# A change to a kernel

A Trainium2 kernel in Tile. Each change is traced through the code before it is run; then its result is given, and at the end why.

## The inputs

From the reference program:

~~~python
D_MODEL = 1024
BATCH = 1
SEQ = 256
DEPTH = 2
CTX_LEN = 256
GRID_W = 64
EPS = 1e-6
A_HEADS = 4
A_QK = 128
A_V = 256
A_WIDTH = A_HEADS * A_V
A_CHUNK = 64
F_BIAS_LO = 3.0
F_BIAS_HI = 6.0
B_HEADS = 8
B_QK = 64
B_V = 128
B_WIDTH = B_HEADS * B_V
B_QBLOCK = 128
ROPE_AXIS_DIM = B_QK // 2
ROPE_THETA = 10000.0
C_GROUPS = 4
C_GROUP_DIM = 256
C_WIDTH = C_GROUPS * C_GROUP_DIM
N_BRANCH = 3
COL_SIZES = (
    A_HEADS * A_QK, A_HEADS * A_QK, A_WIDTH, 4 * A_HEADS, A_WIDTH, A_WIDTH,
    B_HEADS * 2 * B_QK, B_HEADS * 2 * B_QK, B_WIDTH, B_WIDTH,
    C_WIDTH, C_WIDTH,
    N_BRANCH * D_MODEL,
)
D_IN = 2 * A_HEADS * A_QK + 3 * A_WIDTH + 4 * A_HEADS + 4 * B_HEADS * B_QK + 2 * B_WIDTH + 2 * C_WIDTH + N_BRANCH * D_MODEL
HEAD_DIM = 64
MEM_LEN = 256
Q_BLOCK = 128
NEG = -1e30
A_HEADS_2 = 8
A_KV_HEADS = 2
B_KV_HEADS = 2
B_WINDOW = 128
C_HEADS = 8
C_Q_RANK = 256
C_KV_RANK = 128
C_NOPE = 64
C_ROPE = 32
C_V = 64
D_HEADS = 8
D_WIN_R = 8
D_WIN_C = 16
X_HEADS = 4
def setup_inputs(seed=0):
    out = dict(first_inputs(seed))
    for name, value in second_inputs(seed + 1).items():
        if name != "x":
            out[name + "_2"] = value
    return out
def setup_inputs(seed=0):
    import zlib
    import numpy as np
    out = dict(_drawn_inputs(seed))
    spreads = {}
    factors = {'norm_w': 7.103,
     'a_norm_w': 8.0,
     'q_norm_w': 8.0,
     'k_norm_w': 8.0,
     'lambda_q1': 6.69,
     'lambda_k1': 5.162,
     'lambda_q2': 5.05,
     'lambda_k2': 6.487,
     'subln_w': 8.0,
     'g_mix_2': 3.146,
     'g_qa_2': 8.0,
     'g_ka_2': 8.0,
     'sink_b_2': 64.0,
     'g_cq_2': 8.0,
     'g_ckv_2': 8.0,
     'rpb_d_2': 4.803,
     'g_xq_2': 7.324,
     'g_mem_2': 4.435,
     'g_ffn_2': 3.16}
    for name, (base, spread) in spreads.items():
        noise = np.random.default_rng([zlib.crc32(name.encode()), seed]).standard_normal(out[name].shape)
        drawn = base * np.exp(spread * noise) if base else spread * noise
        out[name] = jnp.asarray(drawn.astype(out[name].dtype))
    for name, factor in factors.items():
        out[name] = (out[name] * factor).astype(out[name].dtype)
    return out
~~~

## The kernel

This version passes the check below. Parts that the changes do not touch are left out, as marked.

~~~python
import math
import numpy as np
import concourse.bass as bass
from concourse import mybir
F32 = mybir.dt.float32
F32R = mybir.dt.float32r
I32 = mybir.dt.int32
AF = mybir.ActivationFunctionType
ALU = mybir.AluOpType
AX = mybir.AxisListType
PSUM = bass.MemoryType.PSUM
DRAM = bass.MemoryType.DRAM
P = 128
S = 256
D = 1024
KT = D // P
DEPTH = 2
GRID_W = 64
EPS = 1e-6
THETA = 10000.0
NEG = -1e30
D_FF = 2816
NF = D_FF // P
CW = 1024
UNIT = 516
# ... lines 26 to 33 stand in the diff
GATES_B = [[2] * 8, [2] * 8]
GATES_C = [[0] * 4, [0] * 4]
def _offsets(sizes):
    out, at = {}, 0
# ... lines 38 to 42 left out
CST_2 = [
    ("r1_c", 128), ("r1_s", 128), ("r2_c", 128), ("r2_s", 128),
    ("rc_c", 64), ("rc_s", 64),
    ("win", 512), ("col", 256),
]
CST, N_CST = _offsets([("ident", 128)] + CST_1 + CST_2)
CUT_1 = (CST["mfwd"][0], CST["rope_s"][1])
CUT_2 = (CST["r1_c"][0], CST["col"][1])
DFT, N_DFT = _offsets([("f1", 516), ("cs", 512), ("ns", 256)])
VEC, N_VEC = _offsets(
# ... lines 53 to 57 left out
    + [(f"g_mem{l}", 8) for l in range(2)] + [(f"g_ffn{l}", 8) for l in range(2)]
# ... lines 59 to 61 left out
def _constants():
# ... lines 63 to 88 left out
    a1 = ang(pos, 64)
# ... lines 90 to 94 left out
    win = np.where(np.abs(pos[:, None] - pos[None, :]) <= 128, 0.0, NEG)
    put("win", tok(win))
    cc = np.arange(GRID_W)
    c0 = np.clip(cc - 8, 0, GRID_W - 16)
# ... lines 99 to 106 left out
    cn, sn, ns = co[:128].copy(), si[:128].copy(), -si[:128]
# ... lines 108 to 117 left out
def _flip_group(base, g):
    return np.concatenate([base + 256 * g + np.arange(128), base + 256 * g + 255 - np.arange(128)])
class Stream:
    def __init__(self):
        self.pieces = []
    def add(self, arr, l, k0, nk, cols):
        self.pieces.append((arr, l, k0, nk, np.asarray(cols)))
        return len(self.pieces) - 1
def _fill(pieces, inputs):
    w = np.zeros((len(pieces), P, CW), np.float32)
    for n, (arr, l, k0, nk, cols) in enumerate(pieces):
        a = np.asarray(inputs[arr])
        a = a[l] if l is not None else a
        rows = a[k0 * P:(k0 + nk) * P]
        if arr == "w_c_out":
            src = np.concatenate([_flip_group(0, g) for g in range(4)])
            rows = a[src][k0 * P:(k0 + nk) * P]
        lo = cols[0]
        if np.array_equal(cols, np.arange(lo, lo + len(cols))):
            t = rows[:, lo:lo + len(cols)]
        else:
            t = np.where(cols[None, :] >= 0, rows[:, np.maximum(cols, 0)], np.float32(0))
# ... lines 140 to 142 left out
def interleave(*parts):
    parts = list(parts)
    while parts:
        parts = [p for p in parts if next(p, parts) is not parts]
class Build:
# ... lines 148 to 154 stand in the diff
    def sb(self, tag, shape, dt=F32, bufs=1):
        return self.base.tile(shape, dt, tag=tag, name=self.name(tag), bufs=bufs)
    def u(self, tag, shape=None, dt=F32):
        return self.pool.tile(shape or [P, 512], dt, tag=tag, name=self.name(tag), bufs=self.bufs[tag])
# ... lines 159 to 161 left out
        return self.ps.tile([P, 512], F32, tag=tag, name=self.name(tag), bufs=self.banks[tag])
    def small(self, tag, shape, bufs=4):
        return self.base.tile(shape, F32, tag=tag, name=self.name(tag), bufs=bufs)
    def weights(self, arr, l, k0, nk, cols):
        n = self.stream.add(arr, l, k0, nk, cols)
        width = nk * len(cols)
        raw = self.sb("w_raw", [P, CW], F32, bufs=WEIGHTS["raw"])[:, :width]
        self.nc.sync.dma_start(raw, self.io["wstream"][n, :, :width])
        return self.split_weights(raw, len(cols))
    def split_weights(self, raw, c):
        nc = self.nc
        h, lo = (self.sb("w_" + t, [P, CW], F32R, bufs=WEIGHTS[t])[:, :raw.shape[-1]] for t in ("high", "low"))
        self.n_split += 1
        eng = nc.gpsimd if self.pool_every and self.n_split % self.pool_every == 0 else nc.vector
        n = raw.shape[-1]
        na = n // TUNE["ca"]
        nb = n if eng is nc.gpsimd else n // TUNE["cb"]
        for i in range(0, n, na):
            nc.scalar.copy(h[:, i:i + na], raw[:, i:i + na])
        for i in range(0, n, nb):
            ins = eng.tensor_tensor(lo[:, i:i + nb], raw[:, i:i + nb], h[:, i:i + nb].bitcast(F32), op=ALU.subtract)
# ... lines 183 to 193 left out
    def split(self, h, lo, src, scale=None):
        nc = self.nc
        if scale is None:
            nc.scalar.copy(h, src)
            nc.vector.tensor_tensor(lo, src, h.bitcast(F32), op=ALU.subtract)
        else:
            nc.scalar.activation(h, src, AF.Copy, scale=scale)
            nc.vector.scalar_tensor_tensor(lo, src, scale, h.bitcast(F32), op0=ALU.mult, op1=ALU.subtract)
# ... lines 202 to 223 left out
    def feat(self, w, j, act, t0, tn, nk=KT, k0=0, out=None, first=True, last=True, bank="mm"):
# ... lines 225 to 234 left out
        at = 0
# ... lines 236 to 241 left out
    def rsqrt(self, tag, out, ss, scale, eps=EPS):
# ... lines 243 to 245 left out
        nc.vector.tensor_scalar(v, ss, scale, eps, op0=ALU.mult, op1=ALU.add)
# ... lines 247 to 259 left out
    def rstd_cols(self, acc, tn, dim, tag="rstd", by=1.0):
        if TUNE["hp"]:
            with self.tc.high_priority(TUNE["hp"]):
                return self.rstd_cols_(acc, tn, dim, tag, by)
        return self.rstd_cols_(acc, tn, dim, tag, by)
    def rstd_cols_(self, acc, tn, dim, tag="rstd", by=1.0):
        nc = self.nc
        nt = tn // P
        ps = self.bank("tp")
# ... lines 269 to 273 left out
    def rows(self, r, nt):
        nc = self.nc
        out = self.bank("tp")
        for t in range(nt):
            dg = self.small("diag", [P, P], bufs=2)
            ins = nc.vector.tensor_scalar(dg, self.ident, r[:, t:t + 1], None, op0=ALU.mult)
            nc.tensor.matmul(out[:, t * P:(t + 1) * P], self.ones, dg, start=True, stop=True)
        if TUNE["win"] and self.second: self.chains[-1:] = [(ins, self.n_split)]
        return out[:, :nt * P]
    def rstd_rows(self, acc, tn, dim, tag="rstd", by=1.0):
        return self.rows(self.rstd_cols(acc, tn, dim, tag, by), tn // P)
    def vec(self, name, j=None):
        lo, hi = VEC[name]
        return self.vecs[:, lo:hi] if j is None else self.vecs[:, lo + j:lo + j + 1]
    def cst(self, name):
        lo, hi = CST[name]
        base = CUT_1[0] if hi <= CUT_1[1] else CUT_2[0]
        return self.consts[:, lo - base:hi - base]
    def square_sum(self, acc, src, first, tag, on_pool=False):
        nc = self.nc
        if first:
            nc.scalar.activation(acc, src, AF.Square)
        else:
            t = self.u(tag)[:, :src.shape[-1]]
            nc.scalar.activation(t, src, AF.Square)
            (nc.gpsimd if on_pool else nc.vector).tensor_tensor(acc, acc, t, op=ALU.add)
    def norm_gain(self, h, x, rb, gain, tag):
        nc = self.nc
        tn = rb.shape[-1]
        for k in range(len(gain)):
            t = self.u(tag)[:, :tn]
            nc.vector.scalar_tensor_tensor(t, x[:, k], gain[k], rb, op0=ALU.mult, op1=ALU.mult)
            self.split(h[0][:, k, :tn], h[1][:, k, :tn], t)
    def run(self):
        tc, nc = self.tc, self.nc
        with tc.tile_pool(name="sbuf", bufs=1) as base, \
                tc.tile_pool(name="dram", bufs=1, space=DRAM) as dram:
            self.base, self.dram = base, dram
            self.vecs = self.sb("vecs", [P, N_VEC])
            nc.scalar.dma_start(self.vecs, self.io["vecs"])
            self.ident = self.sb("ident", [P, P])
            nc.scalar.dma_start(self.ident, self.io["consts"][:, :P])
            self.ones = self.sb("ones", [P, P])
            nc.vector.memset(self.ones, 1.0)
            self.acc = self.sb("acc", [P, 512])
            with tc.block(schedule_with_timeline_sim=True):
                with tc.tile_pool(name="first", bufs=1, reuse_waits="tile") as self.pool, \
                        tc.tile_pool(name="psum", bufs=1, space=PSUM) as self.ps:
                    self.bufs, self.banks = FIRST, BANKS
                    self.make_zeroed(4)
# ... lines 324 to 330 stand in the diff
                self.bufs, self.banks = SECOND, BANKS_2
                self.second = True
                self.make_zeroed(4)
                self.load_consts(CUT_2, self.pool, "consts")
# ... lines 335 to 341 left out
    def load_consts(self, cut, pool, tag):
        t = pool.tile([P, KT * S], F32, tag=tag, name=self.name("consts"), bufs=1)
        self.consts, self.spare = t[:, :cut[1] - cut[0]], t[:, cut[1] - cut[0]:]
        self.nc.sync.dma_start(self.consts, self.io["consts"][:, cut[0]:cut[1]])
# ... lines 346 to 352 left out
    def start(self):
        nc = self.nc
        loads = []
        xc = self.xc = self.big()
        for g in range(3):
            loads.append(self.load_group(0, g))
            if g < 2:
                nc.sync.dma_start(xc[:, 4 * g:4 * g + 4], self.io["xT"][:, 4 * g:4 * g + 4])
        cv = self.vec("c")
        e = self.small("silu_e", [P, 16], bufs=1)
        nc.scalar.activation(e, cv, AF.Exp, scale=-1.0)
# ... lines 364 to 366 left out
        nc.vector.tensor_tensor(sc, cv, e, op=ALU.mult)
        self.sc4 = self.sb("sc4", [P, KT, 4], F32R)
# ... lines 369 to 382 stand in the diff
            self.nc.sync.dma_start(mem[i], self.io["memT"][:, 2 * i:2 * i + 2])
        return mem
    def load_group(self, l, g):
        n = [self.stream.add("w_ada", l, 2 * q, 2, _cols(512 * g, 512)) for q in range(4)][0]
        t = self.big().rearrange("p k c -> p (k c)").rearrange("p (n c) -> p n c", n=4)
        for q in range(4):
            self.nc.sync.dma_start(t[:, q], self.io["wstream"][n + q])
        return t
    def ada_group(self, l, groups):
        for g in groups:
            self.ada_product(l, g)
    def ada_product(self, l, g, loaded=None):
        nc = self.nc
        ps = self.mm()[:4, :]
        for q in range(4):
            if loaded is None:
                w = self.weights("w_ada", l, 2 * q, 2, _cols(512 * g, 512))
            else:
                w = self.split_weights(loaded[:, q], 512)
            for k in range(2):
                nc.tensor.matmul(ps, self.sc4[:, 2 * q + k], w[0][:, k], start=(q == 0 and k == 0), stop=False)
                nc.tensor.matmul(ps, self.sc4[:, 2 * q + k], w[1][:, k], start=False, stop=(q == 3 and k == 1))
        row = self.u("y")[:4]
        nc.scalar.copy(row, ps)
        pt = self.bank("tp")[:, :16]
        for j in range(4):
            nc.tensor.transpose(pt[:, 4 * j:4 * j + 4], row[:, j * P:(j + 1) * P], self.ident[:4, :4])
        t = self.small("ada", [P, 16])
        nc.vector.tensor_copy(t, pt)
        tv = t.rearrange("p (j s u) -> p j s u", s=2, u=2)
        out = self.ada[l][:, 4 * g:4 * g + 4]
        nc.vector.tensor_tensor(out, tv[:, :, :, 0], tv[:, :, :, 1], op=ALU.add)
    def ada_finish(self, l, lo, hi):
        nc = self.nc
        a = self.ada[l]
        b0 = VEC[f"b_ada{l}"][0]
        for s in range(2):
            nc.vector.tensor_tensor(a[:, lo:hi, s], a[:, lo:hi, s], self.vecs[:, b0 + lo:b0 + hi], op=ALU.add)
            if lo == 0:
# ... lines 422 to 448 stand in the diff
        kd = self.dram.tile([2, P, 4 * S], F32, tag=f"kd{l}", name=f"kd{l}")
        vd = self.dram.tile([2, P, 1024], F32, tag=f"vd{l}", name=f"vd{l}")
        rb = self.u("h")[:, :S]
        nc.scalar.copy(rb, self.rows(self.mem_r, 2))
        for h in range(4):
            w = self.weights("w_xkv_2", l, 0, KT, _cols(P * h, P))
            ps = self.mm()[:, :S]
            for k in range(KT):
                self.mm3(ps, (w[0][:, k], w[1][:, k]), (hm[k][:, 0], hm[k][:, 1]), k == 0, k == KT - 1)
            t = self.u("g")[:, :S]
            nc.vector.tensor_tensor(t, ps, rb, op=ALU.mult)
            kh, kl = self.u("k", dt=F32R)[:, :S], self.u("k", dt=F32R)[:, :S]
            self.split(kh, kl, t)
            nc.scalar.dma_start(kd[0, :, h * S:(h + 1) * S], kh.bitcast(F32))
            nc.scalar.dma_start(kd[1, :, h * S:(h + 1) * S], kl.bitcast(F32))
            yield
        pss = [self.mm(), self.mm()]
        for q in range(4):
            w = self.weights("w_xkv_2", l, 2 * q, 2, _cols(512, 512))
            for t in range(2):
                for k in range(2):
                    sl = slice(t * P, (t + 1) * P)
                    self.mm3(pss[t], (hm[2 * q + k][:, 0, sl], hm[2 * q + k][:, 1, sl]), (w[0][:, k], w[1][:, k]),
                             q == 0 and k == 0, q == 3 and k == 1)
            yield
        for t in range(2):
            vh, vl = self.u("q", dt=F32R), self.u("q", dt=F32R)
            self.split(vh, vl, pss[t], scale=self.mem_r[:, t:t + 1])
            nc.scalar.dma_start(vd[0, :, t * 512:(t + 1) * 512], vh.bitcast(F32))
            nc.scalar.dma_start(vd[1, :, t * 512:(t + 1) * 512], vl.bitcast(F32))
        self.spill = kd, vd
    def memory_now(self, l):
        nc = self.nc
        hm = self.pool.tile([P, 2, KT, S], F32R, tag="h", name=self.name("h"), bufs=1)
        for i in range(4):
            raw = self.u("load", [P, 2, S])
            nc.sync.dma_start(raw, self.io["memT"][:, 2 * i:2 * i + 2])
            for j in range(2):
                k = 2 * i + j
                self.split(hm[:, 0, k], hm[:, 1, k], raw[:, j], scale=self.vec(f"g_mem{l}", k))
        hm = hm[:, 0], hm[:, 1]
        rb = self.mem_rb
        kt, vt = ([[self.u("act", dt=F32R) for _ in range(2)] for _ in range(2)] for _ in range(2))
        for hd in range(4):
            w = self.weights("w_xkv_2", l, 0, KT, _cols(P * hd, P))
            ps = self.feat(w, 0, hm, 0, S)
            t = self.u("t")[:, :S]
            nc.vector.tensor_tensor(t, ps, rb, op=ALU.mult)
            sl = slice((hd % 2) * S, (hd % 2 + 1) * S)
            self.split(kt[0][hd // 2][:, sl], kt[1][hd // 2][:, sl], t)
        pss = self.tok_wide("w_xkv_2", l, hm, _cols(512, 512))
        for t in range(2):
            self.split(vt[0][t], vt[1][t], pss[t], scale=self.mem_r[:, t:t + 1])
        self.kv = kt, vt
    def memory_back(self):
        kt, vt = [], []
        for i in range(2):
            for dst, src in ((kt, self.spill[0]), (vt, self.spill[1])):
                tiles = [self.u("act", dt=F32R) for _ in range(2)]
                for j in range(2):
                    self.nc.sync.dma_start(tiles[j].bitcast(F32), src[i, :, 512 * j:512 * (j + 1)])
                dst.append(tiles)
        self.kv = kt, vt
# ... lines 512 to 525 stand in the diff
            t = self.u("s")
            (nc.gpsimd if TUNE["hn"] & 1 and (k % 2 or TUNE["hn"] & 4) else nc.vector).tensor_tensor(t, xc[:, k], rbs, op=ALU.mult)
            for s, sl in ((1, slice(0, S)), (0, slice(S, 512))):
                if TUNE["hn"] & 2 and s:
                    nc.vector.tensor_scalar(t[:, sl], t[:, sl], a[:, 8 + k, s:s + 1], a[:, k, s:s + 1], op0=ALU.mult, op1=ALU.add)
                else:
                    nc.scalar.activation(t[:, sl], t[:, sl], AF.Identity, scale=a[:, 8 + k, s:s + 1], bias=a[:, k, s:s + 1])
            self.split(h[0][:, k], h[1][:, k], t)
            yield
        self.h = h
    def hybrid(self, l):
        self.l, self.last = l, l == DEPTH - 1
        last = self.last
        self.t0, self.tn = (S, S) if last else (0, 512)
        self.q0 = 2 if last else 0
# ... lines 541 to 547 stand in the diff
        for hd in range(4):
            q, k, vh, vl = proj
            sc = self.a_scores(q, k)
            gate = [self.gate_pair(A_O + P * f, A_Z + P * f) for f in (2 * hd, 2 * hd + 1)]
            if hd == 0:
                self.b_setup()
            hs = self.a_values(hd, sc, vh, vl)
            if hd < 3:
# ... lines 556 to 569 stand in the diff
                self.b_head(2 * pair + u, y, st)
                self.merge_gates(GATES_B[l][2 * pair + u])
            if l == 0:
# ... lines 573 to 592 stand in the diff
    def gates(self):
        nc, l = self.nc, self.l
        cols = np.full(P, -1)
# ... lines 596 to 599 left out
        ps = self.feat(w, 0, self.h, 0, 512)
        rows = self.u("s")
        nc.vector.tensor_scalar(rows, ps, self.vec(f"b_if{l}"), None, op0=ALU.add)
        pt = self.bank("tp")
        for t in range(4):
            nc.tensor.transpose(pt[:, t * P:(t + 1) * P], rows[:, t * P:(t + 1) * P], self.ident)
# ... lines 606 to 612 left out
        na, th, z, z2, pz, num, lf, lh, ll, ii = (new() for _ in range(10))
        nc.vector.tensor_copy(ii, g[:, :, :, 0])
        nc.vector.tensor_copy(lf, f)
        fl = lambda t: t.rearrange("p a b c -> p (a b c)")
        na, th, z, z2, pz, num, lf, lh, ll, ii = map(fl, (na, th, z, z2, pz, num, lf, lh, ll, ii))
        nc.vector.scalar_tensor_tensor(na, lf, -1.0, lf, op0=ALU.mult, op1=ALU.max)
        nc.scalar.activation(th, na, AF.Tanh, scale=0.5)
# ... lines 620 to 687 left out
        t0, tn = self.t0, self.tn
        w = self.weights("w_in", l, 0, KT, _cols(A_Q + P * hd, P))
        ps = self.feat(w, 0, h, t0, tn)
# ... lines 691 to 693 left out
        ps = self.feat(w, 0, h, 0, 512)
# ... lines 695 to 767 left out
    def a_finish(self, hd, hs, gate, y):
        nc, l, t0, tn = self.nc, self.l, self.t0, self.tn
        ss = self.small("a_ss", [P, 4])
# ... lines 771 to 778 left out
        for j in range(2):
# ... lines 780 to 787 left out
            self.split(y[0][:, f, :tn], y[1][:, f, :tn], yt)
    def silu2(self, cols):
        nc = self.nc
        w = self.weights("w_in", self.l, 0, KT, cols)
        pz = self.feat(w, 0, self.h, self.t0, self.tn)
        t = self.u("g")[:, :self.tn]
        nc.scalar.activation(t, pz, AF.Tanh, scale=0.5)
        nc.vector.scalar_tensor_tensor(t, t, 1.0, pz, op0=ALU.add, op1=ALU.mult)
        return t
    def gate_pair(self, co, cz):
        nc = self.nc
        z = self.silu2(_cols(cz, P))
# ... lines 800 to 802 left out
        nc.scalar.activation(t, po, AF.Tanh, scale=0.5)
        nc.vector.scalar_tensor_tensor(z, t, 1.0, z, op0=ALU.add, op1=ALU.mult)
        return z
    def merge_gates(self, n):
        for _ in range(n):
            self.merge_gate(self.n_gate // KT, self.n_gate % KT)
            self.n_gate += 1
    def merge_gate(self, b, m):
        nc, l, tn = self.nc, self.l, self.tn
        w = self.weights("w_in", l, 0, KT, _cols(M_G + D * b + P * m, P))
        pg = self.feat(w, 0, self.h, self.t0, tn)
        t = self.u("y")[:, :tn]
        nc.scalar.activation(t, pg, AF.Tanh, scale=0.5)
# ... lines 816 to 822 stand in the diff
            po = self.feat(w, 0, self.y, 0, tn)
            t = self.u("w" if m < 6 else "s")[:, :tn]
            nc.sync.dma_start(t, self.gates_out[b, m])
            nc.vector.scalar_tensor_tensor(t, t, 1.0, po, op0=ALU.add, op1=ALU.mult)
            if b > 0:
                prev = self.u("load", [P, UNIT])[:, :tn]
# ... lines 829 to 832 left out
            else:
                self.ysum.append(t)
    def out_proj(self):
        nc, l, tn = self.nc, self.l, self.tn
        y = self.new_y()
        for k in range(KT):
            self.split(y[0][:, k, :tn], y[1][:, k, :tn], self.ysum[k])
        a = self.ada[l]
        if self.last:
            xres = self.xc[:, :, S:]
            xn = self.sb("xres", [P, KT, S])
            acc = self.acc[:, :S]
        else:
            xn = self.big()
        for m in range(KT):
            w = self.weights("w_out", l, 0, KT, _cols(P * m, P))
            po = self.feat(w, 0, y, 0, tn)
            if self.last:
                nc.vector.scalar_tensor_tensor(xn[:, m], po, a[:, 16 + m, 0:1], xres[:, m], op0=ALU.mult, op1=ALU.add)
# ... lines 852 to 897 left out
    def b_norm(self, j, pair, t_from):
        nc, l = self.nc, self.l
        raw = {}
        ss = self.small("b_ss", [P, 2, 8])
        for tp, ps in self.b_proj((B_Q, B_K)[j], pair, t_from):
            raw[tp] = self.u("s")
            nc.scalar.copy(raw[tp], ps.rearrange("p t c -> p (t c)"))
            sq = self.u("y")
# ... lines 906 to 909 left out
        by = 1.0 if j else 64.0
# ... lines 911 to 929 left out
        (nc.gpsimd if TUNE["brope"] else nc.vector).tensor_tensor(x4, x4, c4, op=ALU.mult)
        nc.vector.tensor_tensor(rot, rot, x, op=ALU.add)
        raw[1] = rot
# ... lines 933 to 937 left out
        for tp, ps in self.b_proj(B_V, pair, 0):
# ... lines 939 to 961 left out
    def b_head(self, hd, y, st):
        nc, l, h, last = self.nc, self.l, self.h, self.last
        t0, tn = self.t0, self.tn
# ... lines 965 to 967 left out
        for stream in range(2):
# ... lines 969 to 972 left out
            for qi in range(2):
# ... lines 974 to 977 left out
                sm = self.small("b_sm", [P, 2])
                if nk == 2 and TUNE["one"]:
                    both = self.bank("sc").rearrange("p (u c) -> p u c", u=2)
                for m in range(2):
                    ps = both[:, m] if nk == 2 and TUNE["one"] else self.bank("mm" if (TUNE["bb"] & 1 and hd % 2 and m) or (TUNE["bb"] & 2 and hd >= 6 and m) or (TUNE["bb"] & 4 and hd == 7) else "sc")[:, :nk * P]
                    self.mm_stacked(ps, qs[m][:, qsl], tuple(x[:, :nk * P] for x in ks[m]))
                    nc.vector.reduce_max(mx[:, m:m + 1], ps, axis=AX.X, negate=True)
                    nc.scalar.activation(p[m], ps, AF.Exp, bias=mx[:, m:m + 1], accum_out=sm[:, m:m + 1])
                nc.vector.reciprocal(sm, sm)
                nc.vector.tensor_tensor(sm[:, 1:2], sm[:, 1:2], self.neg_lam, op=ALU.mult)
                self.scale_by(TUNE["bps"], 1, p[1], sm[:, 1:2])
                nc.vector.scalar_tensor_tensor(p[0], p[0], sm[:, 0:1], p[1], op0=ALU.mult, op1=ALU.add)
# ... lines 990 to 992 left out
                for sp in range(nk // 2):
                    sv = pt[:, sp * 256:(sp + 1) * 256].rearrange("p (s c) -> p s c", s=2)
                    self.split(wt[0][sp][:, :, qi * P:(qi + 1) * P], wt[1][sp][:, :, qi * P:(qi + 1) * P], sv)
            c = slice((hd % 2) * P, (hd % 2) * P + P)
# ... lines 997 to 999 left out
        z = self.silu2(_cols(B_Z + P * hd, P))
        sq = self.u("e")[:, :tn]
        nc.scalar.activation(sq, po[:, t0:], AF.Square)
        rb = self.rstd_rows(sq, tn, 128, "b_rs")
        nc.vector.scalar_tensor_tensor(z, po[:, t0:], self.sub_w, z, op0=ALU.mult, op1=ALU.mult)
        nc.vector.tensor_tensor(z, z, rb, op=ALU.mult)
        self.split(y[0][:, hd, :tn], y[1][:, hd, :tn], z)
    def c_project(self, g):
        nc, ns = self.nc, self.tn // S
        u = []
# ... lines 1010 to 1029 stand in the diff
            nc.scalar.dma_start(raw, self.io["dft"][:, lo:hi])
            dft[nm] = tuple(self.u("v", [P, UNIT], F32R)[:, :hi - lo] for _ in range(2))
            self.split(*dft[nm], raw)
        f1 = [x.rearrange("p (k c) -> p k c", k=2) for x in dft["f1"]]
        cn = [x[:, :S] for x in dft["cs"]]
# ... lines 1035 to 1041 stand in the diff
                    ps = self.bank("sc")[:, :258]
                    for j in range(2):
                        self.mm3(ps, (u[j][0][:, e, s], u[j][1][:, e, s]), (f1[0][:, j], f1[1][:, j]), j == 0, j == 1)
                    self.split(f[0][:, e, :129], f[1][:, e, :129], ps[:, 129 * e:129 * e + 129])
                    if e == 1:
                        self.split(f[0][:1, e, :129], f[1][:1, e, :129], ps[:1, :129])
                for j in range(2):
                    ps = self.bank("pv")[:, :S]
                    cols = slice(j, j + P)
                    self.mm3(ps, (f[0][:, 0, cols], f[1][:, 0, cols]), cn, True, False)
                    self.mm3(ps, (f[0][:, 1, cols], f[1][:, 1, cols]), sn[j], False, True)
                    o = self.u("y")[:, :S]
                    nc.vector.scalar_tensor_tensor(o, ps, 0.5, zs[j][:, s * S:(s + 1) * S], op0=ALU.mult, op1=ALU.mult)
                    sl = slice(s * S, (s + 1) * S)
                    self.split(y[0][:, 2 * g + j, sl], y[1][:, 2 * g + j, sl], o)
            self.merge_gates(GATES_C[self.l][g])
    def raw_norm(self, gain, k):
# ... lines 1059 to 1061 left out
        self.split(self.h[0][:, k], self.h[1][:, k], self.xres[:, k], scale=self.vec(gain, k))
# ... lines 1063 to 1065 left out
    def rstd_unit(self, r):
        u = self.u("r")[:, :S]
        self.nc.scalar.copy(u, self.rows(r, 2))
        return u
    def add_residual(self, m, po, gain):
        nc = self.nc
        nc.vector.tensor_tensor(self.xres[:, m], po, self.xres[:, m], op=ALU.add)
        if gain is not None:
            self.raw_norm(gain, m)
        self.square_sum(self.acc[:, :S], self.xres[:, m], m == 0, "t", TUNE["acc"] and m < 7)
# ... lines 1076 to 1081 left out
    def softmax_t(self, ps2, pts, qi, sink=None, row_scale=None):
        nc = self.nc
        mx, sm = self.small("mx", [P, 2]), self.small("sm", [P, 2])
# ... lines 1085 to 1090 left out
        for u in range(2):
            nc.scalar.activation(p[:, u], ps2[:, u], AF.Exp, bias=mx[:, u:u + 1], scale=1.0 if row_scale is None else row_scale,
                                 accum_out=sm[:, u:u + 1])
        if sink is not None:
            e = self.small("sink", [P, 2])
            nc.vector.tensor_tensor(e, sink[0], mx, op=ALU.add)
            nc.scalar.activation(e, e, AF.Exp)
            nc.vector.tensor_tensor(sm, sm, e, op=ALU.add)
        nc.vector.reciprocal(sm, sm)
        pt = self.bank("tp").rearrange("p (u s c) -> p u s c", u=2, s=2)
        for u in range(2):
            self.scale_by(TUNE["ps"], u, p[:, u], sm[:, u:u + 1])
            for s in range(2):
                nc.tensor.transpose(pt[:, u, s], p[:, u, s * P:(s + 1) * P], self.ident)
        sl = slice(qi * P, (qi + 1) * P)
        if TUNE["sp"]:
            self.split(pts[0][:, :, :, sl], pts[1][:, :, :, sl], pt)
        else:
            for u in range(2):
                self.split(pts[0][:, u, :, sl], pts[1][:, u, :, sl], pt[:, u])
    def scale_by(self, way, u, x, col):
        nc = self.nc
        if way == 2 or way == 1 and u:
            nc.scalar.activation(x, x, AF.Copy, scale=col)
        elif way == 3 or way == 4 and u:
            nc.gpsimd.tensor_scalar(x, x, col, None, op0=ALU.mult)
        else:
            nc.vector.tensor_scalar(x, x, col, None, op0=ALU.mult)
    def new_pts(self):
        return tuple(self.u("p", [P, 2, 2, S], F32R) for _ in range(2))
    def pair_values(self, y, k, pts, vs):
        po = self.bank("pv").rearrange("p (u c) -> p u c", u=2)
        for u in range(2):
# ... lines 1124 to 1127 left out
            rows = slice(64 * u, 64 * u + 64)
            self.split(y[0][rows, k, :S], y[1][rows, k, :S], po[rows, u])
    def rope_tok(self, out, x, c, s, n, half):
# ... lines 1131 to 1137 left out
        (nc.gpsimd if TUNE["rope"] else nc.vector).tensor_tensor(o, x, c.unsqueeze(1).broadcast_to([P, n, 2 * half]), op=ALU.mult)
        nc.vector.tensor_tensor(out, o, t.rearrange("p n b c -> p n (b c)"), op=ALU.add)
    def head_norm(self, x, n, gain, by=1.0):
        nc = self.nc
        sq = self.u("t")[:, :n * 64].rearrange("p (n c) -> p n c", n=n)
        nc.scalar.activation(sq, x, AF.Square)
        ss, r = self.small("hn_ss", [P, 8]), self.small("hn_r", [P, 8])
        nc.vector.tensor_reduce(ss[:, :n], sq, axis=AX.X, op=ALU.add)
        self.rsqrt("hn_r", r[:, :n], ss[:, :n], by / 64, by * EPS)
# ... lines 1147 to 1150 left out
    def tok_wide(self, arr, l, h, cols, first=()):
        pss = [self.mm(), self.mm()]
        n = len(cols)
        for q in range(4):
            w = first[q] if q < len(first) else self.weights(arr, l, 2 * q, 2, cols)
# ... lines 1156 to 1158 left out
                    self.mm3(pss[t][:, :n], (h[0][:, 2 * q + k, sl], h[1][:, 2 * q + k, sl]), (w[0][:, k], w[1][:, k]),
                             q == 0 and k == 0, q == 3 and k == 1)
# ... lines 1161 to 1167 stand in the diff
        self.mem_rb = self.rstd_unit(self.mem_r)
        kt_ps, kt_ps2 = self.bank("tp"), self.bank("tp")
        vv = []
        for t in range(2):
            kx = self.u("x")[:, :256]
            nc.scalar.activation(kx, pss[t][:, :256], AF.Copy, scale=r[:, t:t + 1])
            v = tuple(self.u("act", dt=F32R) for _ in range(2))
            vsrc = pss[t][:, 256:].rearrange("p (g c) -> p g c", c=64)
            for dup in range(2):
                o = [x.rearrange("p (g u c) -> p g u c", u=2, c=64)[:, :, dup] for x in v]
                self.split(o[0], o[1], vsrc, scale=r[:, t:t + 1])
            vv.append(v)
            ka = kx[:, :128].rearrange("p (n c) -> p n c", n=2)
            kb = kx[:, 128:].rearrange("p (n c) -> p n c", n=2)
            self.head_norm(ka, 2, self.vec("g_ka"))
            kr = self.u("x")[:, :256]
            kv = kr.rearrange("p (g c) -> p g c", c=64)
            self.rope_tok(kv[:, 0:2], ka, tab["r2_c"][:, t], tab["r2_s"][:, t], 2, 32)
            self.rope_tok(kv[:, 2:4], kb, tab["r1_c"][:, t], tab["r1_s"][:, t], 2, 32)
            for g in range(4):
                nc.tensor.transpose((kt_ps, kt_ps2)[g // 2][:64, (g % 2) * S + t * P:(g % 2) * S + (t + 1) * P], kv[:, g], self.ident)
        kT = []
        for src in (kt_ps, kt_ps2):
            k = self.u("act", dt=F32R), self.zeroed()
            self.stack_k(k, src[:64])
            kT.append(k)
# ... lines 1194 to 1196 left out
        win = self.u("s", dt=F32R)
# ... lines 1198 to 1222 left out
        for pr in range(4):
            for kind in range(2):
                g = pr // 2
                pts = self.new_pts()
                for qi in range(2):
# ... lines 1228 to 1230 left out
                    if kind == 1:
                        nc.tensor.matmul(ps, eye, win[:, qi * S:(qi + 1) * S].unsqueeze(1).broadcast_to([P, 2, S]), start=True, stop=False)
# ... lines 1233 to 1241 left out
    def near_project(self, pr, rb):
        qk = []
        for j in range(2):
# ... lines 1245 to 1247 left out
            self.nc.vector.tensor_tensor(t, ps, rb, op=ALU.mult)
            for u in range(2):
                if j == 0:
                    q = self.u("q", dt=F32R)[:, :S]
                    self.stack_q(q, t[64 * u:64 * u + 64])
                    qk.append(q)
                else:
                    k = self.u("q", dt=F32R)[:, :S], self.zeroed()[:, :S]
                    self.stack_k(k, t[64 * u:64 * u + 64])
                    qk.append(k)
        return qk
# ... lines 1259 to 1265 stand in the diff
            pss = self.tok_wide(arr, 0, h, _cols(416 + 1024, 512))
            vd = []
            for t in range(2):
                v = tuple(self.u("act", dt=F32R) for _ in range(2))
                self.split(v[0], v[1], pss[t], scale=r[:, t:t + 1])
                vd.append(v)
            return vd
        if TUNE["cd"]:
            vd = values()
        comp = []
        for lo, n, gain in ((0, 2, "g_cq"), (256, 1, "g_ckv")):
            acc = self.u("r")[:, :S]
            raw = self.u("x", [P, 2, S])
            for j in range(n):
                w = self.weights(arr, 0, 0, KT, _cols(lo + P * j, P))
                ps = self.feat(w, 0, h, 0, S)
                nc.vector.tensor_tensor(raw[:, j], ps, rb, op=ALU.mult)
                self.square_sum(acc, raw[:, j], j == 0, "t")
            rc = self.rstd_rows(acc, S, n * P, by=96.0 if n == 2 else 1.0)
            c = tuple(self.u("p", [P, 2, S], F32R) for _ in range(2))
            self.norm_gain(c, raw, rc, [self.vec(gain, k) for k in range(n)], "t")
            comp.append(c)
        cq, ckv = comp
        if not TUNE["cd"]:
            vd = values()
        qk = self.near_project(0, rb)
        w = self.weights(arr, 0, 0, KT, _cols(384, 32))
        ps = self.mm()[:32, :S]
# ... lines 1294 to 1340 left out
        for pr in range(4):
            pair = []
            for u in range(2):
                hd = 2 * pr + u
# ... lines 1345 to 1348 left out
                a, b = (self.u("q", [P, 2, S], F32R)[:96] for _ in range(2))
                self.split(a, b, pt)
                pair.append((a, b))
# ... lines 1352 to 1361 left out
            for qi in range(2):
                s2 = self.u("s")
                bias = self.u("load", [P, UNIT])[:, :512]
                nc.sync.dma_start(bias, self.io["rpb"][pr, qi])
# ... lines 1366 to 1368 left out
                ps = self.bank(("sc", "mm")[TUNE["nb"]])
# ... lines 1370 to 1374 left out
            if pr < 3:
                qk = self.near_project(pr + 1, rb)
# ... lines 1377 to 1383 stand in the diff
        r = self.rstd_cols(self.acc[:, :S], S, D)
        rs = self.small("x_rs", [P, 2])
        nc.vector.tensor_scalar(rs, r[:, :2], 128.0 ** -0.5, None, op0=ALU.mult)
        y = self.new_y2()
        for pr in range(2):
            qs = []
            for u in range(2):
                w = self.weights("w_xq_2", l, 0, KT, _cols(P * (2 * pr + u), P))
                ps = self.feat(w, 0, h, 0, S)
                a, b = (self.u("q", dt=F32R)[:, :S] for _ in range(2))
                self.split(a, b, ps)
                qs.append((a, b))
# ... lines 1396 to 1404 left out
            for u in range(2):
                hd = 2 * pr + u
                for s in range(2):
                    sl = slice(hd * P, (hd + 1) * P)
                    self.mm3(po[:, u], (vt[0][s][:, sl], vt[1][s][:, sl]), (pts[0][:, u, s], pts[1][:, u, s]), s == 0, s == 1)
            self.split(y[0][:, 2 * pr:2 * pr + 2, :S], y[1][:, 2 * pr:2 * pr + 2, :S], po)
# ... lines 1411 to 1413 left out
                cache["w"] = self.weights("w_xo_2", l, 0, 4, _cols(P * m, 2 * P))
            return cache["w"], m % 2, 4
# ... lines 1416 to 1422 stand in the diff
            w = self.weights("w_gate_up_2", l, 0, KT, _cols(P * f, P))
            pg = self.feat(w, 0, h, 0, S)
            w = self.weights("w_gate_up_2", l, 0, KT, _cols(D_FF + P * f, P))
            pu = self.feat(w, 0, h, 0, S, bank=("mm", "sc", "pv")[TUNE["fb"]])
            g = self.u("x")[:, :S]
            t = self.u("t")[:, :S]
            nc.vector.tensor_tensor(g, pg, rb, op=ALU.mult)
            nc.scalar.activation(t, g, AF.Tanh, scale=0.5)
            nc.gpsimd.tensor_tensor(g, g, rb, op=ALU.mult)
# ... lines 1432 to 1434 left out
            self.split(a[:, 0], a[:, 1], t)
            act.append(a)
# ... lines 1437 to 1445 left out
    def finish(self):
        nc = self.nc
        r = self.rstd_cols(self.acc[:, :S], S, D)
        for k in range(KT):
            nc.vector.tensor_scalar(self.xres[:, k], self.xres[:, k], self.vec("g_final", k), None, op0=ALU.mult)
# ... lines 1451 to 1504 left out
def kernel(**inputs):
# ... lines 1506 to 1511 left out
    io = {n: nc.dram_tensor(n, t.shape, F32, kind="ExternalInput").ap() for n, t in arrays.items()}
    io["wstream"] = nc.dram_tensor("wstream", (N_PIECES, P, CW), F32, kind="ExternalInput").ap()
    io["out"] = nc.dram_tensor("out_0_dram", (S, D), F32, kind="ExternalOutput").ap()
# ... lines 1515 to 1521 left out
N_PIECES = 538
~~~

## The check

Each version is built for the chip and then run in the instruction-level simulator with its race detector on. The run must end, and the outputs must be finite and agree with the reference within bounds. A version can fail by a data race, a semaphore race, a deadlock, NaN or inf, wrong values, a read of memory that it has not written, or a refusal by the build. The simulator fills memory that was never written with NaN and refuses most reads of bytes that still belong to an earlier tile. Tile gives a tile its slot at its first write; tiles of one tag take their slots in the order in which the code first writes them, while other ready work may be reordered; a deadlock over slots is found when the kernel is built. The race detector takes semaphore waits and drains, with what follows from them, as order. Queue order serves between TensorE's matmuls and transposes, except in the row-tile case below; on another engine it does not order a compute instruction's write after an earlier compute instruction's read, whatever the distance. It also counts as data races, when nothing orders them, two engines on one PSUM bank and 32-partition quadrant, reads included; two matmuls from different row tiles of one tiling mode into one bank and quadrant; and two Pool instructions in which different Q7 cores both read or both write the same 16 partitions, the cores being counted from each operand's start partition. A wait on an engine's compute instruction covers its earlier compute instructions. Most reads of SBUF or PSUM bytes last written under another tensor's name are refused, padding included.

## Change 1, to the kernel above

~~~diff
--- before.py
+++ after.py
@@ -26,8 +26,9 @@
 FIRST = dict(load=2, q=4, k=4, v=8, w=6, s=3, h=2, e=3, g=2, y=2)
 SECOND = dict(load=2, act=16, q=8, p=4, x=4, e=3, s=2, t=3, r=2)
 WEIGHTS = dict(raw=3, high=3, low=3)
-POOL = dict(t=0, e=0, start=0, a=0, b=2, c=0, merge=0, ab=1, cd=0, x=3, f=0)
-TUNE = dict(aorder=1, ps=1, bps=2, acc=1, rope=0, brope=1, hp=0, hn=1, ms=1, early=3, bb=0, one=0, sp=1, fb=0, nb=1, cd=0, win=0, sk=3, rp=0, ca=1, cb=1)
+POOL = dict(t=2, e=1, start=3, g0=1, g1=1, a0=0, a1=0, b0=2, b1=1, c0=3, c1=3, merge0=0, merge1=0, ab=1, cd=0, x=3, f=0)
+OFF = dict(b0=1, x=2)
+TUNE = dict(mg=0, mk=[0,0,2,2,0], rt='y', ag=1, cf=[3,4], c3=1, ct=['hv','kq','se','ss'], aorder=1, ps=1, bps=2, acc=1, rope=0, brope=1, hp=0, hn=1, ms=1, early=3, bb=0, one=0, sp=1, fb=0, nb=1, cd=0, win=0, sk=3, rp=0, ca=1, cb=1)
 BANKS = dict(mm=3, sc=2, tp=2, pv=1)
 BANKS_2 = dict(mm=3, sc=2, tp=2, pv=1)
 GATES_A = [[2, 2, 2, 2], [2, 2, 2, 2]]
@@ -148,7 +149,9 @@
     def __init__(self, tc, io, stream):
         self.tc, self.nc, self.io, self.stream = tc, tc.nc, io, stream
         self.n = self.n_split = 0; self.second = False; self.chains = []
-        self.pool_every = POOL["start"]
+        self.share("start")
+    def share(self, part):
+        self.pool_every, self.n_split = POOL[part], OFF.get(part, 0)
     def name(self, s):
         self.n += 1
         return f"{s}_{self.n}"
@@ -324,7 +327,7 @@
                     self.start()
                     for l in range(DEPTH):
                         self.hybrid(l)
-                    self.pool_every = POOL["e"]
+                    self.share("e")
                     self.early = self.wide_pieces("w_in_ab_2", 0, AB_KV, range(TUNE["early"]))
             with tc.tile_pool(name="second", bufs=1, reuse_waits="tile") as self.pool, \
                     tc.tile_pool(name="psum2", bufs=1, space=PSUM) as self.ps:
@@ -369,14 +372,22 @@
         sv = sc.rearrange("p (k t) -> p k t", t=2)
         self.split(self.sc4[:, :, 0:4:2], self.sc4[:, :, 1:4:2], sv)
         self.ada = {0: self.sb("ada0", [P, 24, 2]), 1: self.sb("ada1", [P, 24, 2])}
+        self.load_consts(CUT_1, self.base, "xres")
         for g in range(4):
-            self.ada_product(0, g, loads[g] if g < 3 else self.load_group(0, g))
+            self.ada_product(0, g, loads[g] if g < 3 else None)
             if g == 1:
                 r = self.hybrid_stats()
+            if g == TUNE["mg"]:
+                kv = self.memory_kv(1, self.memory_scaled(1))
+            for _ in range(TUNE["mk"][g]):
+                next(kv, None)
         self.ada_finish(0, 0, 16)
-        for _ in self.hybrid_norm(0, r):
+        norm = self.hybrid_norm(0, r)
+        for _ in range(TUNE["mk"][4]):
+            next(kv, None); next(norm, None)
+        for _ in norm:
             pass
-        self.load_consts(CUT_1, self.base, "xres")
+        self.kv_rest = kv
     def load_memory(self):
         mem = [self.u("w", [P, 2, S]) for _ in range(4)]
         for i in range(4):
@@ -422,27 +433,23 @@
                 nc.vector.scalar_tensor_tensor(a[:, 8:16, s], a[:, 8:16, s], 1.0, self.vec(f"norm_w{l}"), op0=ALU.add, op1=ALU.mult)
             if hi == 24:
                 nc.vector.tensor_scalar(a[:, 16:24, s], a[:, 16:24, s], 0.5, None, op0=ALU.mult)
-    def memory_stats(self):
+    def memory_scaled(self, l):
         nc = self.nc
         acc = self.spare[:, :S]
-        for i in range(4):
-            raw = self.u("load", [P, UNIT])[:, :2 * S]
-            nc.sync.dma_start(raw.rearrange("p (k c) -> p k c", k=2), self.io["memT"][:, 2 * i:2 * i + 2])
+        hm = []
+        for i, raw in enumerate(self.load_memory()):
             sq = self.u("e")
-            nc.scalar.activation(sq, raw, AF.Square)
+            nc.scalar.activation(sq, raw.rearrange("p k c -> p (k c)"), AF.Square)
+            for j in range(2):
+                t = self.u("v", [P, 2, S], F32R)
+                self.split(t[:, 0], t[:, 1], raw[:, j], scale=self.vec(f"g_mem{l}", 2 * i + j))
+                hm.append(t)
             if i == 0:
                 nc.gpsimd.tensor_tensor(acc, sq[:, :S], sq[:, S:], op=ALU.add)
             else:
                 for j in range(2):
                     nc.gpsimd.tensor_tensor(acc, acc, sq[:, j * S:(j + 1) * S], op=ALU.add)
         self.mem_r = self.rstd_cols(acc, S, D, "mem")
-    def memory_scaled(self, l):
-        hm = []
-        for i, raw in enumerate(self.load_memory()):
-            for j in range(2):
-                t = self.u("v", [P, 2, S], F32R)
-                self.split(t[:, 0], t[:, 1], raw[:, j], scale=self.vec(f"g_mem{l}", 2 * i + j))
-                hm.append(t)
         return hm
     def memory_kv(self, l, hm):
         nc = self.nc
@@ -512,14 +519,12 @@
     def hybrid_stats(self):
         for k in range(KT):
             self.square_sum(self.acc, self.xc[:, k], k == 0, "e")
-        return self.rstd_cols(self.acc, 512, D)
-    def hybrid_norm(self, l, r):
+        rb = self.u(TUNE["rt"])
+        self.nc.scalar.copy(rb, self.rstd_rows(self.acc, 512, D))
+        return rb
+    def hybrid_norm(self, l, rbs):
         nc = self.nc
         xc = self.xc
-        rb = rbs = self.rows(r, 4)
-        if TUNE["hn"] & 1:
-            rbs = self.u("y")
-            nc.scalar.copy(rbs, rb)
         h = self.big(F32R), self.big(F32R)
         a = self.ada[l]
         for k in range(KT):
@@ -541,7 +546,7 @@
         self.gates_out = self.dram.tile([3, KT, P, self.tn], F32, tag=f"gates{l}", name=f"gates{l}")
         self.yacc = self.dram.tile([KT, P, self.tn], F32, tag=f"yacc{l}", name=f"yacc{l}")
         self.n_gate = 0
-        self.pool_every = POOL["a"]
+        self.share("g" + str(self.l))
         self.gates()
         y = self.new_y()
         proj = self.a_project(0)
@@ -556,14 +561,14 @@
                 proj = self.a_project(hd + 1)
             self.a_finish(hd, hs, gate, y)
             self.merge_gates(GATES_A[l][hd])
-            if l == 0 and hd == TUNE["ms"]:
-                self.memory_stats()
-            if l == 0 and hd in (1, 3):
-                self.ada_group(0, range(4 + hd // 2, 5 + hd // 2))
-        self.pool_every = POOL["b"]
+            if hd == 0:
+                self.share("a" + str(self.l))
+            if hd in (1, 3) and (l == 0 or TUNE["ag"]):
+                self.ada_group(l, range(4 + hd // 2, 5 + hd // 2))
+        self.share("b" + str(self.l))
         st = self.b_stage1(0)
         self.merge("w_a_out", 0)
-        self.pool_every = POOL["b"]
+        self.share("b" + str(self.l))
         y = self.new_y()
         for pair in range(4):
             for u in range(2):
@@ -573,20 +578,23 @@
                 self.ada_group(1, range(pair, pair + 1))
             if pair < 3:
                 st = self.b_stage1(pair + 1)
-        first = self.c_project(0)
+        first = [self.c_project(0)]
+        zs = self.c_gates(0)
+        first += [self.c_project(g) for g in range(1, TUNE["cf"][self.l])]
         self.merge("w_b_out", 1)
-        self.branch_c(first)
+        self.branch_c(first, zs)
         self.merge("w_c_out", 2)
+        if l == 0 or TUNE["ag"]:
+            self.ada_finish(l, 16, 24)
         if l == 0:
-            self.ada_finish(0, 16, 24)
             self.ada_finish(1, 0, 16)
         self.out_proj()
         if l == 0:
-            self.pool_every = POOL["t"]
-            hm = self.memory_scaled(1)
-            interleave(self.hybrid_norm(1, self.hybrid_stats()), self.memory_kv(1, hm))
-            self.ada_group(1, range(4, 6))
-            self.ada_finish(1, 16, 24)
+            self.share("t")
+            interleave(self.hybrid_norm(1, self.hybrid_stats()), self.kv_rest)
+            if not TUNE["ag"]:
+                self.ada_group(1, range(4, 6))
+                self.ada_finish(1, 16, 24)
     def new_y(self):
         self.y = self.pair(self.tn)
         return self.y
@@ -816,7 +824,7 @@
         nc.scalar.dma_start(self.gates_out[b, m], t)
     def merge(self, arr, b):
         nc, l, tn = self.nc, self.l, self.tn
-        self.pool_every = POOL["merge"]
+        self.share("merge" + str(self.l))
         self.ysum = []
         for m in range(KT):
             w = self.weights(arr, l, 0, KT, _cols(P * m, P))
@@ -1010,20 +1018,27 @@
         for j in range(2):
             w = self.weights("w_in", self.l, 0, KT, _cols(C_U + 256 * g + P * j, P))
             ps = self.feat(w, 0, self.h, self.t0, self.tn)
-            t = self.u("e")[:, :self.tn].rearrange("p (s t) -> p s t", s=ns)
+            t = self.u(TUNE["ct"][2][g >= TUNE["cf"][self.l]])[:, :self.tn].rearrange("p (s t) -> p s t", s=ns)
             nc.scalar.copy(t, ps.rearrange("p (s t) -> p s t", s=ns))
-            eo = self.u("s")[:, :self.tn].rearrange("p (e s t) -> p e s t", e=2, s=ns)
+            eo = self.u(TUNE["ct"][3][g >= TUNE["cf"][self.l]])[:, :self.tn].rearrange("p (e s t) -> p e s t", e=2, s=ns)
             for e, op in enumerate((ALU.add, ALU.subtract)):
                 nc.vector.tensor_tensor(eo[:, e, :, 1:], t[:, :, 1:P], t[:, :, S - 1:P:-1], op=op)
                 nc.vector.tensor_tensor(eo[:, e, :, :1], t[:, :, :1], t[:, :, P:P + 1], op=op)
-            a, b = (self.u("kq"[j], dt=F32R)[:, :self.tn].rearrange("p (e s t) -> p e s t", e=2, s=ns) for _ in range(2))
+            tag = TUNE["ct"][0 if g == 0 else 1 if g < 3 else TUNE["c3"]][j]
+            if ns == 2:
+                a, b = (self.u(tag, [P, 2, 2, P], F32R) for _ in range(2))
+            else:
+                ab = self.u(tag, [P, 2, 2, 1, P], F32R)
+                a, b = ab[:, 0], ab[:, 1]
             self.split(a, b, eo)
             u.append((a, b))
+        return u
+    def c_gates(self, g):
         fl = _flip_group(C_Z, g)
-        return u, [self.silu2(fl[P * j:P * (j + 1)]) for j in range(2)]
-    def branch_c(self, first):
+        return [self.silu2(fl[P * j:P * (j + 1)]) for j in range(2)]
+    def branch_c(self, first, zs):
         nc, tn = self.nc, self.tn
-        self.pool_every = POOL["c"]
+        self.share("c" + str(self.l))
         dft = {}
         for nm, (lo, hi) in DFT.items():
             raw = self.u("load", [P, UNIT])[:, :hi - lo]
@@ -1035,7 +1050,8 @@
         sn = [dft["ns"], [x[:, S:] for x in dft["cs"]]]
         y = self.new_y()
         for g in range(4):
-            u, zs = first if g == 0 else self.c_project(g)
+            u = first[g] if g < len(first) else self.c_project(g)
+            zs = zs if g == 0 else self.c_gates(g)
             for s in range(tn // S):
                 f = tuple(self.u("w", [P, 2, 130], F32R) for _ in range(2))
                 for e in range(2):
@@ -1161,7 +1177,7 @@
         return [p[:, :n] for p in pss]
     def mixer_ab(self, l):
         nc, h = self.nc, self.h
-        self.pool_every = POOL["ab"]
+        self.share("ab")
         r = self.rstd_cols(self.acc[:, :S], S, D)
         tab = {nm: self.cst(nm).rearrange("p (t c) -> p t c", t=2) for nm in ("r1_c", "r1_s", "r2_c", "r2_s")}
         pss = self.tok_wide("w_in_ab_2", 0, h, AB_KV, self.early)
@@ -1259,7 +1275,7 @@
     def mixer_cd(self, l):
         nc, h = self.nc, self.h
         arr = "w_in_cd_2"
-        self.pool_every = POOL["cd"]
+        self.share("cd")
         r = self.rstd_cols(self.acc[:, :S], S, D)
         rb = self.rstd_unit(r)
         def values():
@@ -1377,7 +1393,7 @@
         self.residual(y, lambda m: (self.weights("w_out_cd_2", 0, 0, KT, _cols(P * m, P)), 0, KT), f"g_xq{l}")
     def cross(self, l):
         nc, h = self.nc, self.h
-        self.pool_every = POOL["x"]
+        self.share("x")
         if l > 0:
             self.memory_back()
         kt, vt = self.kv
@@ -1416,7 +1432,7 @@
         self.residual(y, pieces, f"g_ffn{l}")
     def ffn(self, l):
         nc, h = self.nc, self.h
-        self.pool_every = POOL["f"]
+        self.share("f")
         rb = self.rstd_unit(self.rstd_cols(self.acc[:, :S], S, D))
         act = []
         for f in range(NF):
~~~

### Trace

**Step 1. The diff, hunk by hunk.**
- POOL, OFF, TUNE: per-part split shares; new knobs `mg=0`, `mk=[0,0,2,2,0]`, `rt='y'`, `ag=1`, `cf=[3,4]`, `c3=1`, `ct=['hv','kq','se','ss']`. `FIRST` is unchanged: v=8, w=6, h=2, e=3, k=4, q=4, s=3, y=2, g=2.
- `share`: sets `pool_every` and resets `n_split`.
- `run`: `share("e")`.
- `start`: `load_consts` moves ahead of the loop; group 3 goes through `weights`; `memory_kv(1, memory_scaled(1))` is created at g=0, advanced by `mk`, and the remainder is stored in `kv_rest`.
- `memory_stats` is folded into `memory_scaled` (tags w, e, v, and `spare`).
- `hybrid_stats` returns a "y" tile [P,512]; `hybrid_norm` takes it.
- `hybrid`: ada groups 4 and 5 of layer l inside the A loop; `c_project` for up to `cf` groups ahead of `merge("w_b_out", 1)`; the tail interleaves `kv_rest`.
- `merge`, `mixer_*`, `cross`, `ffn`: `share` calls.
- `c_project`: tags h and v for g=0, k and q otherwise, s or e for the temporary; `c_gates` is separated. `branch_c`: takes the list.

**Step 2. `share`.** Keys asked for: start, e, g0/g1, a0/a1, b0/b1, merge0/merge1, c0/c1, t, ab, cd, x, f. All are in POOL. A shared pool engine does `eng.tensor_tensor(lo..., raw..., h...)`, whose operands are all SBUF, so no PSUM operand bars GpSimd.

**Step 3. Stream count.** `load_group(0, 3)` added 4 pieces; `weights("w_ada", 0, 2*q, 2, ...)` for q=0..3 also adds 4. Layer 1 groups 4 and 5 move but keep 8 pieces. The four `w_xkv_2` head pieces and four value pieces remain. N_PIECES is not disturbed.

**Step 4. Is `self.spare` set before `acc = self.spare[:, :S]`?** `self.load_consts(CUT_1, self.base, "xres")` now precedes the g loop, and `memory_scaled` is called in trip g=0. The first access of `acc` is the Pool write for i=0, `nc.gpsimd.tensor_tensor(acc, sq[:, :S], sq[:, S:])`; later adds read what that wrote. The consts DMA writes only the columns below `spare`. Reads are initialized.

**Step 5. The start loop by hand.**
- g=0: `ada_product`, then `memory_scaled(1)`: four w tiles (6 slots), sq from e (3 slots), and for i=0..3, j=0..1 one `t = self.u("v", [P, 2, S], F32R)`, so 8 v tiles in `hm`. The v tag has 8 slots: all are taken. `next` is called 0 times.
- g=1: `hybrid_stats` takes a y slot for `rb`; 0 calls. The `row = self.u("y")[:4]` of groups 2 and 3 cycles through the other y slot, which its transposes free.
- g=2: two calls. The first sets `rb = self.u("h")`, runs h=0 and stops at `yield`; the second runs h=1.
- g=3: two calls, h=2 and h=3.
- `mk[4]` is 0, so no further call. `self.kv_rest = kv`.

After four calls the generator stands at the yield of the fourth head. What does it still read? The value part: `self.mm3(pss[t], (hm[2 * q + k][:, 0, sl], hm[2 * q + k][:, 1, sl]), ...)` for q=0..3, k=0..1. That reads hm[0] through hm[7], every v tile. These reads are written into the program only in `interleave(self.hybrid_norm(1, self.hybrid_stats()), self.kv_rest)`, at the end of `hybrid(0)`. All 8 v slots therefore remain owned through the whole body of hybrid(0).

**Step 6. Does hybrid(0) ask for a v tile?** Part of the A code is left out, and nothing is taken from it. Printed lines are enough:
- `c_project(0)`: `tag = TUNE["ct"][0 if g == 0 ...][j]` gives 'h' for j=0 and 'v' for j=1. With tn=512, ns=2, so `a, b = (self.u(tag, [P, 2, 2, P], F32R) for _ in range(2))` asks for two v tiles, and `self.split(a, b, eo)` writes them.
- `branch_c`: `dft[nm] = tuple(self.u("v", [P, UNIT], F32R)... for _ in range(2))` for three names, six more v tiles.

The ninth v tile, the j=1 `a` at the latest, must wait until some hm tile is released. A release depends on all accessors of the tile, including the value matmuls of step 5.

**Step 7. Could the value matmuls run ahead, since they do not read anything of hybrid(0)?** They need `w = self.weights("w_xkv_2", l, 2 * q, 2, _cols(512, 512))`, which takes w_raw, w_high and w_low slots, 3 each. Tiles of one tag are first written in code order. Between stand the weights of `c_project(1)`, `merge("w_b_out", 1)`, `merge("w_c_out", 2)` and `out_proj`. In `merge("w_c_out", 2)` each `feat` consumes `self.y`, which `branch_c` fills from `f`, which is formed from `u` and the dft tiles in v. With 3 slots per weight tag and eight pieces in that merge alone, the later pieces cannot be written until the earlier feats have read theirs. So the xkv value weights are behind the v tiles, and the v tiles are behind the xkv value matmuls. The cycle is:
v tile of `c_project(0)` → release of hm → value matmuls → w_high slot → feats of `merge("w_c_out", 2)` → y → `branch_c` → v tile of `c_project(0)`.
No reordering breaks it. The previous code took `hm` only at the end of hybrid(0), after the last use of v by `branch_c`, and consumed it entirely there.

**Step 8. The tag h.** `rb` in `memory_kv` has its last read in the h=3 product, before the fourth yield, so only one h slot was used and it comes free. `c_project(0)` takes two of two. This place has no lock.

**Step 9. k, q and g.** For l=0, `cf` is 3: g=1 and g=2 take 2+2 k and 2+2 q tiles, filling 4 and 4. The g=3 projection occurs in the loop after g=1 and g=2 have been read. For l=1, one `ab` tile [P,2,2,1,P] is 512 elements, one per g and j, 3 of each tag. `zs` holds both g slots until group 0 ends, and `c_gates(1)` follows. `silu2` is not called in between by `merge`. These counts fit.

**Step 10. Layer-1 ada.** With `ag`, groups 4 and 5 of layer 1 run in its A loop and `ada_finish(1, 16, 24)` precedes `out_proj`, where `a[:, 16 + m, 0:1]` is read. Columns 0..15 were finished in layer 0. Order is kept.

**Step 11. Weighing.** The one finding is the slot cycle on tag v: eight slots held by `hm` across hybrid(0), with at least eight more v tiles wanted inside it. It is independent of timing and comes before any simulation, since a deadlock over slots is found at build. The forecast is a deadlock reported while the kernel is built.

Verdict before the run: it deadlocks (chance of passing: 3 in 100).

### Result

The version deadlocked.

~~~text
DeadlockException: Deadlock detected!
Tile a_w_574_2972 (needed by I-2973, InstTensorScalarPtr from kernel.py::793) is waiting for a slot of tag 'a_w' of pool 'sbuf' (bufs=4); all of that tag's slots are held by a_w_330_1613, a_w_332_1623, a_w_444_2267, a_w_446_2277.
Tile rope_c_1991_10643 (needed by I-10645, InstTensorTensor from kernel.py::894) is waiting for a slot of tag 'rope_c' of pool 'sbuf' (bufs=1); all of that tag's slots are held by rope_c_253_1186.
Tile rope_s_1992_10644 (needed by I-10646, InstTensorTensor from kernel.py::898) is waiting for a slot of tag 'rope_s' of pool 'sbuf' (bufs=1); all of that tag's slots are held by rope_s_254_1187.
Tile v_183_760 (needed by I-763, InstTensorScalarPtr from kernel.py::664) is waiting for a slot of tag 'v' of pool 'first' (bufs=8); all of that tag's slots are held by v_36_166, v_37_169, v_39_175, v_40_178, v_42_185, v_43_188, v_45_195, v_46_198.
Tile w_high_339_1664 (needed by I-1666, InstTensorCopy from kernel.py::183) is waiting for a slot of tag 'w_high' of pool 'sbuf' (bufs=3); all of that tag's slots are held by w_high_309_1460, w_high_312_1466, w_high_334_1630.
Tile w_raw_359_1786 (needed by I-1787, InstDMACopy from kernel.py::172) is waiting for a slot of tag 'w_raw' of pool 'sbuf' (bufs=3); all of that tag's slots are held by w_raw_338_1662, w_raw_349_1718, w_raw_354_1752.
Tile mm_317_1525 (needed by I-1526, InstMatmult from kernel.py::194) is waiting for a slot of tag 'mm' of pool 'psum' (bufs=3); all of that tag's slots are held by mm_216_906, mm_219_961, mm_314_1470.
If the tiles on a line above must be live at the same time, raise bufs= for their tag or give some of them another tag.
  line 1532, in kernel: with _tile.TileContext(nc) as tc:
~~~

## Trying a fix

Steps 5 to 7 found it: v_183_760 waits while v_36_166 to v_46_198, the eight hm tiles, hold all 8 slots across hybrid(0). The repair can run the generator's remaining five calls, the value part included, before hybrid(0); the idle knob mk[4] supplies exactly that.

~~~diff
--- before.py
+++ after.py
@@ -29,5 +29,5 @@
 POOL = dict(t=2, e=1, start=3, g0=1, g1=1, a0=0, a1=0, b0=2, b1=1, c0=3, c1=3, merge0=0, merge1=0, ab=1, cd=0, x=3, f=0)
 OFF = dict(b0=1, x=2)
-TUNE = dict(mg=0, mk=[0,0,2,2,0], rt='y', ag=1, cf=[3,4], c3=1, ct=['hv','kq','se','ss'], aorder=1, ps=1, bps=2, acc=1, rope=0, brope=1, hp=0, hn=1, ms=1, early=3, bb=0, one=0, sp=1, fb=0, nb=1, cd=0, win=0, sk=3, rp=0, ca=1, cb=1)
+TUNE = dict(mg=0, mk=[0,0,2,2,5], rt='y', ag=1, cf=[3,4], c3=1, ct=['hv','kq','se','ss'], aorder=1, ps=1, bps=2, acc=1, rope=0, brope=1, hp=0, hn=1, ms=1, early=3, bb=0, one=0, sp=1, fb=0, nb=1, cd=0, win=0, sk=3, rp=0, ca=1, cb=1)
 BANKS = dict(mm=3, sc=2, tp=2, pv=1)
 BANKS_2 = dict(mm=3, sc=2, tp=2, pv=1)
~~~

Nine calls finish the generator: four heads, four value pieces, and the splits and stores. The value part needs two of three mm banks and four of four q slots, and hybrid_norm takes neither. All hm tiles are then released without work from hybrid(0), and the tail's interleave drops an exhausted generator. The stream keeps its piece count. The remaining risk is a second slot fault in left-out lines, such as the early c_project tiles on h. Chance of passing: 87 in 100.

The patched version passed the check.

The run confirms that the build and the check pass once the generator ends in `start`; the patched version was not run on a chip. The patch cures the fault: the value products are now written before `hybrid(0)`. It gives up the overlap of the value part with `hybrid_norm(1, ...)`, since `self.kv_rest` reaches the tail exhausted. Building `hm` just before the tail's `interleave` would also mend it, but would give up the early key heads.

## Why change 1 failed

The deciding rule is slot order by tag, which the section on the check gives: tiles of one tag are first written in code order. The weight tiles that a parked generator has yet to write therefore come after all weight tiles of the code in between, even when its products read nothing from that code. Before the change, `hm` was built just before the `interleave` that finished `memory_kv`, so no tile of it stayed live across `hybrid(0)`.

On a chip. The build stops while the instructions are being ordered, so no program exists and nothing reaches a chip.

The trace in hindsight. The forecast was right, and for the right cause. Steps 5, 6 and 7 decided it and hold.

Step 6 placed the ninth v tile at `c_project(0)` "at the latest"; the message shows an earlier waiter, on a line left out, which that wording allows. Step 7's path through `branch_c` is therefore one valid cycle, though the build already stalls at the earlier tile.

The result settles that the value products do not overtake. The k, q and g counts of step 9 and the layer-1 ada order also stand in the patched version, which keeps those lines and passed. So does step 8's early release of the h slot: `memory_kv` still takes `rb` in `start` there, and `c_project(0)` still takes two h tiles later.

To carry over. When a generator is started early and parked, list every tile that its unissued part still reads. Compare those with the `bufs` of each tag that the code in between requests, and check whether the unissued part shares any tag with that code.
